# Moving the PSUM evacuation of the per-chunk token-major b operand from the Vector engine to the Scalar engine in the chunked RWKV-7 section

A Trainium2 kernel in raw Bass, reviewed for correctness before it was run.

## The reference

~~~python
import jax, jax.numpy as jnp
from jax import lax
import numpy as np
D_MODEL = 1024
BATCH = 1
SEQ = 1024
DEPTH = 1
DEC_BATCH = 8
DEC_SEQ = 8
PAST_LEN = 2048
PAGE_SIZE = 128
HEAD_DIM = 64
N_RWKV_HEADS = 8
RWKV_WIDTH = N_RWKV_HEADS * HEAD_DIM
N_Q_HEADS = 8
N_KV_HEADS = 2
GROUP = N_Q_HEADS // N_KV_HEADS
ATT_WIDTH = N_Q_HEADS * HEAD_DIM
KV_WIDTH = N_KV_HEADS * HEAD_DIM
MIX_WIDTH = RWKV_WIDTH + ATT_WIDTH
DECAY_LORA = 64
AAA_LORA = 64
GATE_LORA = 128
RWKV_COLS = 3 * RWKV_WIDTH + DECAY_LORA + AAA_LORA + GATE_LORA
IN_COLS = RWKV_COLS + ATT_WIDTH + 2 * KV_WIDTH
RWKV_SPLITS = (RWKV_WIDTH, 2 * RWKV_WIDTH, 3 * RWKV_WIDTH,
               3 * RWKV_WIDTH + DECAY_LORA, 3 * RWKV_WIDTH + DECAY_LORA + AAA_LORA)
WINDOW = 128
ROPE_THETA = 500000.0
ROPE_DIM = HEAD_DIM // 4
D_FF = 2816
N_ADA = 9
NORM_EPS = 1e-5
LNX_EPS = 64e-5
NEG_INF = -1e30
kernel_name = 'hymba_rwkv7_swa_sink_macaron_adaln_step'
def rms_norm(x, g):
    xf = x.astype(jnp.float32)
    y = xf * lax.rsqrt(jnp.mean(xf * xf, axis=-1, keepdims=True) + NORM_EPS)
    return (y * g.astype(jnp.float32)).astype(x.dtype)
def modulate(x, g, shift, scale):
    return rms_norm(x, g) * (1 + scale) + shift
def swiglu(h, w_gu, w_down):
    gate, up = jnp.split(h @ w_gu, 2, axis=-1)
    return (jax.nn.silu(gate) * up) @ w_down
def partial_rope(x, pos):
    inv_freq = ROPE_THETA ** (-jnp.arange(0, ROPE_DIM, 2, dtype=jnp.float32) / ROPE_DIM)
    ang = pos.astype(jnp.float32)[:, None] * inv_freq[None, :]
    cos, sin = jnp.cos(ang)[:, None, :], jnp.sin(ang)[:, None, :]
    xr = x[..., :ROPE_DIM].astype(jnp.float32)
    x1, x2 = xr[..., :ROPE_DIM // 2], xr[..., ROPE_DIM // 2:]
    rot = jnp.concatenate([x1 * cos - x2 * sin, x2 * cos + x1 * sin], axis=-1)
    return jnp.concatenate([rot.astype(x.dtype), x[..., ROPE_DIM:]], axis=-1)
def window_mask(q_pos, k_pos):
    qp, kp = q_pos[..., :, None], k_pos[..., None, :]
    return (kp <= qp) & (qp - kp < WINDOW) & (kp >= 0)
def sink_attention(q, k, v, mask, sinks):
    s = jnp.einsum('...qhgd,...khd->...hgqk', q.astype(jnp.float32), k.astype(jnp.float32)) * (HEAD_DIM ** -0.5)
    s = jnp.where(mask, s, NEG_INF)
    sink = sinks.astype(jnp.float32).reshape(N_KV_HEADS, GROUP, 1, 1)
    m = jnp.maximum(jnp.max(s, axis=-1, keepdims=True), sink)
    p = jnp.exp(s - m)
    p = p / (jnp.sum(p, axis=-1, keepdims=True) + jnp.exp(sink - m))
    o = jnp.einsum('...hgqk,...khd->...qhgd', p, v.astype(jnp.float32))
    return o.astype(v.dtype)
def swa_prompt(q, k, v, sinks):
    B, S = q.shape[:2]
    nb = S // WINDOW
    qb = q.reshape(B, nb, WINDOW, N_KV_HEADS, GROUP, HEAD_DIM)
    kb = k.reshape(B, nb, WINDOW, N_KV_HEADS, HEAD_DIM)
    vb = v.reshape(B, nb, WINDOW, N_KV_HEADS, HEAD_DIM)
    def with_prev(t):
        prev = jnp.pad(t[:, :-1], ((0, 0), (1, 0), (0, 0), (0, 0), (0, 0)))
        return jnp.concatenate([prev, t], axis=2)
    blk = jnp.arange(nb)[:, None] * WINDOW
    q_pos = blk + jnp.arange(WINDOW)[None, :]
    k_pos = blk - WINDOW + jnp.arange(2 * WINDOW)[None, :]
    mask = window_mask(q_pos, k_pos)[None, :, None, None]
    o = sink_attention(qb, with_prev(kb), with_prev(vb), mask, sinks)
    return o.reshape(B, S, ATT_WIDTH), k[:, -WINDOW:], v[:, -WINDOW:]
def swa_sample(q, k, v, k_buf, v_buf, pos0, sinks):
    B, T = q.shape[:2]
    kk = jnp.concatenate([k_buf.astype(k.dtype), k], axis=1)
    vv = jnp.concatenate([v_buf.astype(v.dtype), v], axis=1)
    q_pos = pos0 + jnp.arange(T)
    k_pos = jnp.concatenate([pos0 - WINDOW + jnp.arange(WINDOW), q_pos])
    mask = window_mask(q_pos, k_pos)[None, None, None]
    o = sink_attention(q.reshape(B, T, N_KV_HEADS, GROUP, HEAD_DIM), kk, vv, mask, sinks)
    return o.reshape(B, T, ATT_WIDTH), kk[:, -WINDOW:], vv[:, -WINDOW:]
def wkv7_step(S, inp):
    r, d, k, v, a, b = inp
    sa = jnp.einsum('bhij,bhj->bhi', S, a)
    S = S * d[:, :, None, :] + sa[..., None] * b[:, :, None, :] + v[..., None] * k[:, :, None, :]
    return S, jnp.einsum('bhij,bhj->bhi', S, r)
def rwkv7_heads(u, u_prev, S0, lw):
    f32 = jnp.float32
    B, T, _ = u.shape
    u_shift = jnp.concatenate([u_prev[:, None, :].astype(u.dtype), u[:, :-1]], axis=1)
    z = u + (u_shift - u) * lw['mu_shift']
    r, k, v, zw, za, zg = jnp.split(z, RWKV_SPLITS, axis=-1)
    w_log = -jax.nn.softplus(-(lw['rwkv_w0'] + jnp.tanh(zw) @ lw['rwkv_w2'])) - 0.5
    decay = jnp.exp(-jnp.exp(w_log.astype(f32)))
    a = jax.nn.sigmoid(lw['rwkv_a0'] + za @ lw['rwkv_a2'])
    g = jax.nn.sigmoid(zg) @ lw['rwkv_g2']
    heads = lambda t: t.astype(f32).reshape(B, T, N_RWKV_HEADS, HEAD_DIM)
    kk = heads(k * lw['rwkv_k_k'])
    kk = kk * lax.rsqrt(jnp.maximum(jnp.sum(kk * kk, axis=-1, keepdims=True), 1e-24))
    k = k * (1 + (a - 1) * lw['rwkv_k_a'])
    rh, kh, vh, ah, dh = heads(r), heads(k), heads(v), heads(a), heads(decay)
    seq = tuple(t.transpose(1, 0, 2, 3) for t in (rh, dh, kh, vh, -kk, kk * ah))
    S_new, o = lax.scan(wkv7_step, S0.astype(f32), seq)
    o = o.transpose(1, 0, 2, 3)
    mu = jnp.mean(o, axis=-1, keepdims=True)
    var = jnp.mean(jnp.square(o - mu), axis=-1, keepdims=True)
    o = ((o - mu) * lax.rsqrt(var + LNX_EPS)).reshape(B, T, RWKV_WIDTH)
    o = o * lw['ln_x_w'].astype(f32) + lw['ln_x_b'].astype(f32)
    bonus = jnp.sum(rh * kh * lw['rwkv_r_k'].astype(f32), axis=-1, keepdims=True) * vh
    o = (o + bonus.reshape(B, T, RWKV_WIDTH)) * g.astype(f32)
    return o.astype(u.dtype), S_new
def parallel_heads(h, u_prev, S0, k_buf, v_buf, pos0, lw):
    B, T, _ = h.shape
    proj = h @ lw['w_in']
    u = proj[..., :RWKV_COLS]
    q, k, v = jnp.split(proj[..., RWKV_COLS:], (ATT_WIDTH, ATT_WIDTH + KV_WIDTH), axis=-1)
    rwkv_out, S_new = rwkv7_heads(u, u_prev, S0, lw)
    pos = pos0 + jnp.arange(T)
    q = partial_rope(q.reshape(B, T, N_Q_HEADS, HEAD_DIM), pos)
    k = partial_rope(k.reshape(B, T, N_KV_HEADS, HEAD_DIM), pos)
    v = v.reshape(B, T, N_KV_HEADS, HEAD_DIM)
    if k_buf is None:
        att_out, k_new, v_new = swa_prompt(q, k, v, lw['attn_sinks'])
    else:
        att_out, k_new, v_new = swa_sample(q, k, v, k_buf, v_buf, pos0, lw['attn_sinks'])
    out = jnp.concatenate([rwkv_out, att_out], axis=-1) @ lw['w_out']
    return out, (S_new, u[:, -1], k_new, v_new)
def decoder_layer(x, c, S0, u_prev, k_buf, v_buf, pos0, lw):
    mods = (jax.nn.silu(c) @ lw['w_ada'] + lw['b_ada']).reshape(c.shape[0], N_ADA, 1, D_MODEL)
    sh1, sc1, gt1, sh2, sc2, gt2, sh3, sc3, gt3 = [mods[:, i] for i in range(N_ADA)]
    x = x + 0.5 * gt1 * swiglu(modulate(x, lw['norm_ffn1'], sh1, sc1), lw['ffn1_w_gu'], lw['ffn1_w_down'])
    m, st = parallel_heads(modulate(x, lw['norm_mix'], sh2, sc2), u_prev, S0, k_buf, v_buf, pos0, lw)
    x = x + gt2 * m
    x = x + 0.5 * gt3 * swiglu(modulate(x, lw['norm_ffn2'], sh3, sc3), lw['ffn2_w_gu'], lw['ffn2_w_down'])
    return x, st
def setup_inputs(seed: int = 0) -> dict:
    key = jax.random.key(seed)
    ks = iter(jax.random.split(key, 40))
    nrm = lambda shape, s: jax.random.normal(next(ks), shape, jnp.float32) * s
    uni = lambda shape, lo, hi: jax.random.uniform(next(ks), shape, jnp.float32, lo, hi)
    L = DEPTH
    return {
        'x_prompt': nrm((BATCH, SEQ, D_MODEL), 1.0),
        'x_sample': nrm((DEC_BATCH, DEC_SEQ, D_MODEL), 1.0),
        'c_prompt': nrm((BATCH, D_MODEL), 1.0),
        'c_sample': nrm((DEC_BATCH, D_MODEL), 1.0),
        'state_wkv': nrm((L, DEC_BATCH, N_RWKV_HEADS, HEAD_DIM, HEAD_DIM), 0.3),
        'state_shift': nrm((L, DEC_BATCH, RWKV_COLS), 1.0),
        'cache_k': nrm((L, DEC_BATCH, WINDOW, N_KV_HEADS, HEAD_DIM), 1.0),
        'cache_v': nrm((L, DEC_BATCH, WINDOW, N_KV_HEADS, HEAD_DIM), 1.0),
        'w_ada': nrm((L, D_MODEL, N_ADA * D_MODEL), 0.5 * D_MODEL ** -0.5),
        'b_ada': nrm((L, N_ADA * D_MODEL), 0.02),
        'norm_ffn1': 1.0 + nrm((L, D_MODEL), 0.02),
        'ffn1_w_gu': nrm((L, D_MODEL, 2 * D_FF), D_MODEL ** -0.5),
        'ffn1_w_down': nrm((L, D_FF, D_MODEL), D_FF ** -0.5),
        'norm_mix': 1.0 + nrm((L, D_MODEL), 0.02),
        'w_in': nrm((L, D_MODEL, IN_COLS), D_MODEL ** -0.5),
        'mu_shift': uni((L, RWKV_COLS), 0.0, 1.0),
        'rwkv_w0': uni((L, RWKV_WIDTH), -5.0, 0.0),
        'rwkv_w2': nrm((L, DECAY_LORA, RWKV_WIDTH), 0.5 * DECAY_LORA ** -0.5),
        'rwkv_a0': nrm((L, RWKV_WIDTH), 0.5),
        'rwkv_a2': nrm((L, AAA_LORA, RWKV_WIDTH), 0.5 * AAA_LORA ** -0.5),
        'rwkv_g2': nrm((L, GATE_LORA, RWKV_WIDTH), GATE_LORA ** -0.5),
        'rwkv_k_k': 0.85 + nrm((L, RWKV_WIDTH), 0.02),
        'rwkv_k_a': 1.0 + nrm((L, RWKV_WIDTH), 0.02),
        'rwkv_r_k': nrm((L, N_RWKV_HEADS, HEAD_DIM), 0.1),
        'ln_x_w': 1.0 + nrm((L, RWKV_WIDTH), 0.02),
        'ln_x_b': nrm((L, RWKV_WIDTH), 0.02),
        'attn_sinks': nrm((L, N_Q_HEADS), 1.0),
        'w_out': nrm((L, MIX_WIDTH, D_MODEL), MIX_WIDTH ** -0.5),
        'norm_ffn2': 1.0 + nrm((L, D_MODEL), 0.02),
        'ffn2_w_gu': nrm((L, D_MODEL, 2 * D_FF), D_MODEL ** -0.5),
        'ffn2_w_down': nrm((L, D_FF, D_MODEL), D_FF ** -0.5),
        'norm_final': 1.0 + nrm((D_MODEL,), 0.02),
    }
def reference(x_prompt, x_sample, c_prompt, c_sample, state_wkv, state_shift, cache_k, cache_v,
              w_ada, b_ada, norm_ffn1, ffn1_w_gu, ffn1_w_down, norm_mix, w_in, mu_shift,
              rwkv_w0, rwkv_w2, rwkv_a0, rwkv_a2, rwkv_g2, rwkv_k_k, rwkv_k_a, rwkv_r_k,
              ln_x_w, ln_x_b, attn_sinks, w_out, norm_ffn2, ffn2_w_gu, ffn2_w_down, norm_final):
    xp, xs = x_prompt, x_sample
    bp = x_prompt.shape[0]
    p_states, s_states = [], []
    for l in range(DEPTH):
        lw = {'w_ada': w_ada[l], 'b_ada': b_ada[l], 'norm_ffn1': norm_ffn1[l],
              'ffn1_w_gu': ffn1_w_gu[l], 'ffn1_w_down': ffn1_w_down[l], 'norm_mix': norm_mix[l],
              'w_in': w_in[l], 'mu_shift': mu_shift[l], 'rwkv_w0': rwkv_w0[l], 'rwkv_w2': rwkv_w2[l],
              'rwkv_a0': rwkv_a0[l], 'rwkv_a2': rwkv_a2[l], 'rwkv_g2': rwkv_g2[l],
              'rwkv_k_k': rwkv_k_k[l], 'rwkv_k_a': rwkv_k_a[l], 'rwkv_r_k': rwkv_r_k[l],
              'ln_x_w': ln_x_w[l], 'ln_x_b': ln_x_b[l], 'attn_sinks': attn_sinks[l],
              'w_out': w_out[l], 'norm_ffn2': norm_ffn2[l], 'ffn2_w_gu': ffn2_w_gu[l],
              'ffn2_w_down': ffn2_w_down[l]}
        S0_p = jnp.zeros((bp, N_RWKV_HEADS, HEAD_DIM, HEAD_DIM), jnp.float32)
        u0_p = jnp.zeros((bp, RWKV_COLS), xp.dtype)
        xp, st_p = decoder_layer(xp, c_prompt, S0_p, u0_p, None, None, 0, lw)
        xs, st_s = decoder_layer(xs, c_sample, state_wkv[l], state_shift[l], cache_k[l], cache_v[l], PAST_LEN, lw)
        p_states.append(st_p)
        s_states.append(st_s)
    y_prompt = rms_norm(xp, norm_final)
    y_sample = rms_norm(xs, norm_final)
    prompt_wkv = jnp.stack([st[0] for st in p_states])
    prompt_shift = jnp.stack([st[1] for st in p_states])
    prompt_k = jnp.stack([st[2] for st in p_states])
    prompt_v = jnp.stack([st[3] for st in p_states])
    sample_wkv = jnp.stack([st[0] for st in s_states])
    sample_shift = jnp.stack([st[1] for st in s_states])
    sample_k = jnp.stack([st[2] for st in s_states])
    sample_v = jnp.stack([st[3] for st in s_states])
    return (y_prompt, y_sample, prompt_wkv, prompt_shift, prompt_k, prompt_v,
            sample_wkv, sample_shift, sample_k, sample_v)
_drawn_inputs = setup_inputs
def setup_inputs(seed=0):
    import zlib
    import numpy as np
    out = dict(_drawn_inputs(seed))
    spreads = {}
    factors = {'norm_ffn1': 8.0,
     'ln_x_w': 182.015,
     'ln_x_b': 183.311,
     'attn_sinks': 200.0,
     'norm_ffn2': 22.336,
     'norm_final': 23.459,
     'rwkv_r_k': 8.0}
    for name, (base, spread) in spreads.items():
        noise = np.random.default_rng([zlib.crc32(name.encode()), seed]).standard_normal(out[name].shape)
        drawn = base * np.exp(spread * noise) if base else spread * noise
        out[name] = __import__('jax').numpy.asarray(drawn.astype(out[name].dtype))
    for name, factor in factors.items():
        out[name] = (out[name] * factor).astype(out[name].dtype)
    return out
~~~

## The kernel before

This version passed the check below.

Parts that the change does not touch are left out, as marked.

~~~python
from contextlib import ExitStack
import numpy as np
import concourse.bass as bass
from concourse import mybir
F32 = mybir.dt.float32
F32R = mybir.dt.float32r
ALU = mybir.AluOpType
ACT = mybir.ActivationFunctionType
AX = mybir.AxisListType
P = 128
D = 1024
KD = D // P
NP_TOK = 1024
NSEQ = 8
TSEQ = 8
NS_TOK = NSEQ * TSEQ
T = NP_TOK + NS_TOK
D_FF = 2816
N_ADA = 9
HD = 64
RW = 512
PAIRS = RW // P
U_COLS = 1792
UC = U_COLS // P
WINDOW = 128
EPS = 1e-5
LNX_EPS = 64e-5
TILES = [(0, 384), (384, 352), (736, 352)]
TW = 384
NT = len(TILES)
LEVELS = (1, 2, 4, 8, 16, 32)
ROWS1 = [("b_ada", N_ADA * KD), ("norm_ffn1", KD), ("norm_mix", KD), ("norm_ffn2", KD)]
NORM_OF = {1: "norm_ffn1", 4: "norm_mix", 7: "norm_ffn2"}
# ... lines 34 to 43 left out
BASE = 16512
KB = 1024
TB = T * 4
CONST_AT = BASE
X_AT = BASE + 17 * KB
HH_AT = X_AT + KD * TB
HL_AT = HH_AT + KD * TB
WT_AT = HL_AT + KD * TB
ACT_AT = WT_AT + 64 * KB
TMP_AT = ACT_AT + 4 * TB
END = 229368
SLOT = 1536
UTILES = [(0, 384), (384, 384), (768, 320)]
TW_U = 384
KEPT_AT = WT_AT + 60 * KB + 25088
def up32(n):
    return (n + 31) // 32 * 32
def make_constants():
# ... lines 62 to 76 left out
    for m in LEVELS:
        t, s = lo[:, None] // m, lo[None, :] // m
        out[f"lev{m}"] = blk & (t % 2 == 1) & (s == t - 1)
    out["lev1T"] = out["lev1"].T
    for name in [f"lev{m}" for m in LEVELS] + ["lev1T", "ident"]:
        out[f"{name}_folded"] = out[name][:, 0:HD] + out[name][:, HD:P]
# ... lines 83 to 102 left out
def rope_tables():
    pos = np.concatenate([np.arange(NP_TOK), np.tile(2048 + np.arange(TSEQ), NSEQ)]).astype(np.float32)
# ... lines 105 to 112 left out
CONST = make_constants()
CONST_COL = {}
# ... lines 115 to 118 left out
NCONST = _at
class Core:
    def __init__(self, nc, dram, ctx):
        self.nc, self.dram, self.ctx = nc, dram, ctx
        self.phase_sems = []
        self.banks = [ctx.enter_context(nc.psum_tensor(f"banks{i}", [P, 2, 512], F32)) for i in range(4)]
# ... lines 125 to 164 left out
    def sem(self, name):
        sem = self.nc.alloc_semaphore(name)
# ... lines 167 to 409 left out
class Inputs:
    NX = NP_TOK // P + 1
# ... lines 412 to 551 left out
OUT_WHOLE = 5
OUT_ORDER = [(n, t) for n in range(OUT_WHOLE) for t in range(NT)] + [(n, t) for t in range(NT) for n in range(OUT_WHOLE, KD)]
class OutWeights:
    SPLITS = (43520, 24 * KB, 32 * KB, 51712)
# ... lines 556 to 571 left out
class Outputs:
    TOKENS = [(0, 128), (128, 128), (256, 128), (384, 128), (512, 128), (640, 96), (736, 128), (864, 128), (992, 96)]
    SETS = [0, 1, 0, 1, 0, 2, 1, 0, 2]
    LAST = 6
# ... lines 576 to 682 left out
LOW, HIGH = range(0, KD // 2), range(KD // 2, KD)
FIRST_ORDER = [(t, c) for t, chunks in ((0, LOW), (1, LOW), (0, HIGH), (1, HIGH), (2, LOW), (2, HIGH)) for c in chunks]
def ffn(k, name, w_gu, w_down, i_shift):
# ... lines 686 to 688 left out
    FC = 2
    NGRP = D_FF // P // FC
    NU = FC * NT
    ND = KD * NT
# ... lines 693 to 721 left out
    else:
# ... lines 723 to 725 left out
        NOUT = len(OUT_ORDER)
        outputs = Outputs(k)
    LATE = range(1, 4) if first else range(1, 1)
# ... lines 729 to 1249 left out
QKV_AT = X_AT
R1_AT = X_AT + 6 * TB
U_AT = WT_AT
R2_AT = U_AT + 60 * KB
GATE_AT = R2_AT + TB + 4 * RW + 4 * PAIRS * P
WIN_ORDER = [14, 15, 16, 17, 18, 19, 12, 13, 4, 5, 6, 7, 0, 1, 2, 3, 8, 9, 10, 11]
N_QKV = 6
U_SLOTS = NT * (len(WIN_ORDER) - N_QKV)
ATT_UNITS = [(b, cp) for b in range(NP_TOK // WINDOW) for cp in range(2)]
SAMPLE = 6
ATT_UNITS.insert(SAMPLE, (None, None))
NA = len(ATT_UNITS)
NK = WINDOW + TSEQ
UNITS = [(t, m) for t in range(len(UTILES)) for m in range(PAIRS)]
NU = len(UNITS)
# ... lines 1265 to 1276 left out
def rwkv_keys(k, win, u_last, max_done, ss_done, t_done, o_done, kk_ready, last_done):
    d = k.dram
    C = float(np.exp(-0.5))
# ... lines 1280 to 1290 left out
    KEEP_FROM = NP_TOK - TW_U
    KEEP0 = [0 if a < UTILES[-1][0] else a - KEEP_FROM for a, n in UTILES]
    NT_U = len(UTILES)
# ... lines 1294 to 1304 left out
    BACK_BANKS = (2, 3, 4, 6)
    BACK_AT = {1: (0, 1, 2), 2: (3, 4), 3: (5, 6, 7), 4: (8, 9), 5: (10, 11)}
# ... lines 1307 to 1495 left out
def input_projection(k):
# ... lines 1497 to 1529 left out
    LAST = 2 * NA + 2
    NC = len(WIN_ORDER)
    NR = NSEQ * UC
    TAIL = NP_TOK - TILES[2][0]
# ... lines 1534 to 1907 left out
                    r = slice(32 * t, 32 * t + 8)
                    ins = dve.tensor_scalar(k.kk_rows[r, 0:n], bank_t[0][r, 0:n], 1e-24, None, ALU.max)
                ins.then_inc(ss_done, 1)
            def rope(c):
                if c == 0:
                    dve.wait_ge(tab_in, 32)
                dve.wait_ge(rot_in[c % 2], 64 * (c // 2 + 1))
                dve.tensor_tensor(rot[c % 2][:], rot[c % 2][:], sin[:], ALU.mult)
                dve.tensor_tensor(k.qkv[:, c], k.qkv[:, c], cos[:], ALU.mult)
                dve.drain()
                dve.tensor_tensor(k.qkv[:, c], k.qkv[:, c], rot[c % 2][:], ALU.add).then_inc(roped, 1)
            def masked(u):
                (b, cp), j = ATT_UNITS[u], u % 2
                sink, mask = sinks(u), k.c("mask_s" if b is None else "mask_p")
                dve.wait_ge(s_mm, u + 1)
                if u == 0:
                    dve.wait_ge(rows_done, 1)
                if u >= 2:
                    dve.wait_ge(t_mm, u - 1)
                for i in range(4):
                    c, h = i // 2, i % 2
                    dve.tensor_tensor_reduce(prob[j][:, c, h, keys(b)], bank_s[h][:, score_part(u, c)], mask[:, keys(b)], 1.0,
                                             sink[:, i:i + 1], ALU.add, ALU.max, k.mx[j][:, i:i + 1])
                dve.drain()
                dve.tensor_tensor(k.es[j], sink, k.mx[j], ALU.subtract)
                dve.tensor_scalar(k.neg_mx[j], k.mx[j], -1.0, None, ALU.mult).then_inc(max_done, 1)
            def normalised(u):
                b, j = ATT_UNITS[u][0], u % 2
                dve.wait_ge(exp_done, u + 1)
                dve.tensor_tensor(k.sums[j], k.sums[j], k.es[j], ALU.add)
                dve.drain()
                dve.reciprocal(k.sums[j], k.sums[j])
                dve.drain()
                for i in range(4):
                    p = prob[j][:, i // 2, i % 2, keys(b)]
                    ins = dve.tensor_scalar(p, p, k.sums[j][:, i:i + 1], None, ALU.mult)
                ins.then_inc(norm_done, 1)
            norm.inverse(dve, 2)
            norm.scaled(dve, 2, False)
            dve.tensor_scalar(k.one_mu, k.par2[:, AT2["mu_shift"]:AT2["mu_shift"] + UC], -1.0, 1.0, ALU.mult, ALU.add)
            dve.tensor_scalar(k.one_ka, k.par2[:, AT2["rwkv_k_a"]:AT2["rwkv_k_a"] + PAIRS], -1.0, 1.0, ALU.mult, ALU.add)
            dve.memset(k.kk_rows[:], 1.0)
            dve.wait_ge(prev_mm, 1)
            dve.tensor_copy(k.prev[:], k.psum[7][:, 0:NR])
            dve.drain().then_inc(prev_done, 1)
            for n in range(NC):
                if n >= N_QKV:
                    for t in range(NT):
                        s = slot(n, t)
                        add_previous(n, t)
                        if s % 2 == 1 and s // 2 < NA:
                            masked(s // 2)
                            normalised(s // 2)
                        if s == LAST + 3:
                            key_norms()
                        if s == LAST + 4:
                            dve.wait_ge(root_done, 1)
                            dve.reciprocal(k.kk_rows[0:72, :], k.kk_rows[0:72, :]).then_inc(kk_ready, 1)
                if n + 2 < NC:
                    head(n + 2)
                if 1 <= n <= 5:
                    rope(n - 1)
            keys_vector(dve)
LOCAL_LEVELS = LEVELS[1:]
LOCAL_LAST = f"t{LOCAL_LEVELS[-1]}"
LATE_EARLY = ((16, 2), (32, 4))
LOCAL_PE = ["gram_b", "gram_k", "gram_a", "tok"] + [step for m in LOCAL_LEVELS for step in (f"x{m}", f"turn{m // 2}", f"t{m}")]
LOCAL_DVE = ["mask_b", "mask_k", "level1"] + [f"{s}{m}" for m in LOCAL_LEVELS for s in ("x", "t")]
TURNS = len(LOCAL_LEVELS)
SEQ_PE = ["w", "u", "s", "o"]
SEQ_ACT = ["w", "u", "o"]
HALVES = (slice(0, HD), slice(HD, P))
NCHUNK = NP_TOK // HD
def count(steps, done, name):
    return len(steps) * done + steps.index(name) + 1
class ChunkSet:
    def __init__(self, k, n, at):
        self.mb = k.at(f"mb{n}", at, [P, 2, PAIRS, HD])
        self.mk = k.at(f"mk{n}", at + 2 * KB, [P, 2, PAIRS, HD])
        self.vk_tok = k.at(f"vk_tok{n}", at + 4 * KB, [P, 2, PAIRS, HD])
        self.b_tok = k.at(f"b_tok{n}", at + 6 * KB, [P, PAIRS, HD])
        self.tt = k.at(f"tt{n}", at + 7 * KB, [P, PAIRS, HD])
        self.v_tok, self.k_tok = self.vk_tok[:, 0], self.vk_tok[:, 1]
class Local:
    def __init__(self, k, s, at):
        self.s = s
        self.t = k.at(f"t{s}", at, [P, PAIRS, HD])
        self.t_pairs = self.t[:].rearrange("p (g e) j -> p g e j", e=2)
        self.x = {m: k.at(f"x{s}_{m}", at + KB if m == 2 else X_AT + 18 * TB + 8 * KB + KB * (4 * s + LOCAL_LEVELS.index(m) - 1),
                          [P, PAIRS, HD]) for m in LOCAL_LEVELS}
        self.bank = [k.psum[2 * s + n] for n in range(2)]
        self.pair = k.banks[s]
        self.turn_bank = k.psum[5 - s]
        self.pe, self.dve, self.tok, self.turned = (
            k.sem(f"local{s}_{n}") for n in ("pe_steps", "dve_steps", "tok_done", "turned"))
def half(bank, n):
    return bank[:, 256 * n:256 * n + 256].rearrange("p (m j) -> p m j", m=PAIRS)
def by_kind(bank):
    return bank[:].rearrange("p (g m j) -> p g m j", g=2, m=PAIRS)
def heads_mm(pe, out, lhs, rhs, start=True, stop=True):
    for m in range(PAIRS):
        for r in HALVES:
            ins = pe.matmul(out[r, m], lhs[r, m], rhs[r, m], start=start and m == 0, stop=stop and m == PAIRS - 1)
    return ins
def heads_both(pe, straight, cross):
    (out, lhs, rhs, start, stop), (out_x, lhs_x, rhs_x, start_x, stop_x, done_x) = straight, cross
    for m in range(PAIRS):
        for r in HALVES:
            ins = pe.matmul(out[r, m], lhs[r, m], rhs[r, m], start=start and m == 0, stop=stop and m == PAIRS - 1)
        for r, other in zip(HALVES, reversed(HALVES)):
            ins_x = pe.matmul(out_x[other, m], lhs_x[r, m], rhs_x[r, m], start=start_x and m == 0, stop=stop_x and m == PAIRS - 1)
    if done_x is not None:
        ins_x.then_inc(done_x, 1)
    return ins
QUADRANTS = ((0, 0), (1, 1), (0, 1), (1, 0))
def by_pair(t):
    return t.rearrange("p (g e) j -> p g e j", e=2)
def by_row(t):
    return t.rearrange("p (r g) j -> p r g j", r=2)
def quarter(pair, q):
    return pair[:].rearrange("p b (g q j) -> p b g q j", g=2, j=HD)[:, :, :, q]
def quarter_columns(pair, q):
    return pair[:].rearrange("p b (g q j) -> p (b g) q j", g=2, j=HD)[:, :, q]
def pairs_to_rows(pe, pair, lhs, rhs, start=True, stop=True, crossed=False):
    out = quarter(pair, 0)
    for g in range(2):
        for h, e in QUADRANTS:
            ins = pe.matmul(out[HALVES[e], 1 - h if crossed else h, g], lhs[HALVES[h], g, e], rhs[HALVES[h], g, e],
                            start=start and g == 0, stop=stop and g == 1)
    return ins
def rows_to_pairs(pe, pair, lhs, rhs):
    out = quarter(pair, 1)
    for g in range(2):
        for e, r in QUADRANTS:
            ins = pe.matmul(out[HALVES[r], e, g], lhs[HALVES[e], r, g], rhs[HALVES[e], r, g], start=g == 0, stop=g == 1)
# ... lines 2043 to 2045 left out
FINISH = [(t, m) for m in reversed(range(PAIRS)) for t in range(2)] + [(2, m) for m in reversed(range(PAIRS))]
FTILES = [(0, 384), (384, 384), (768, 256)]
FSAMPLE = len(FINISH)
FEARLY = 2 * PAIRS
SAMPLE_CHUNK = NCHUNK
SAMPLE_LEVELS = (2, 4)
def rwkv_heads(k):
    d = k.dram
    region_b = X_AT + 22 * TB
    slots = [U_AT + j * TB for j in range(UC)]
    sets = [ChunkSet(k, n, R2_AT + 8 * KB * n) for n in range(3)] + [ChunkSet(k, 3, region_b)]
    streams = [Local(k, s, R2_AT + 24 * KB + 2 * KB * s) for s in range(2)]
    state, w_new, u_new = (k.at(n, slots[12] + KB * j, [P, PAIRS, HD]) for j, n in enumerate(("state", "w_new", "u_new")))
# ... lines 2059 to 2070 left out
    NI = NCHUNK // 2
    NE = NP_TOK // HD
# ... lines 2073 to 2089 left out
    SROWS = slice(96, 104)
# ... lines 2091 to 2124 left out
    with k.nc.Block() as block:
        @block.gpsimd
        def _(pool):
# ... lines 2128 to 2138 left out
            for m in range(PAIRS):
                pool.wait_ge(state_done, 2 * m + 1)
                pool.tensor_tensor(k.bon[:, m], k.bon[:, m], k.u[:, 8 + m], ALU.mult).then_inc(bonus_full, 1)
            pool.wait_ge(streams[0].pe, count(LOCAL_PE, NI, "tok"))
            pool.memset(a_pad[:], 0.0)
            pool.drain()
# ... lines 2145 to 2181 left out
        def _(pe):
            ident = k.c("ident")
            eye = k.c("ident_folded").unsqueeze(1).broadcast_to([P, PAIRS, HD])
            def grams(st, c):
                n = c // 2
                if n >= 1:
                    pe.wait_ge(st.dve, count(LOCAL_DVE, n - 1, LOCAL_LAST))
                b, kk = b_of(c), k_of(c)
                ar = a_and_r[:, :, 0:PAIRS, HD * c:HD * c + HD].rearrange("p g m j -> p m g j")
# ... lines 2191 to 2196 left out
            def turns(st, c):
                n = c // 2
                if c == SAMPLE_CHUNK:
                    pe.wait_ge(ends_done, 1)
                    pe.wait_ge(st.dve, count(LOCAL_DVE, n, "mask_b"))
                    heads_mm(pe, half(st.bank[0], 0), a_of(c), b_of(c))
                    heads_mm(pe, half(st.bank[0], 1), b_end, eye).then_inc(st.pe, 1)
                    pe.wait_ge(st.dve, count(LOCAL_DVE, n, "mask_k"))
                    heads_mm(pe, half(st.bank[1], 0), v_of(c), eye)
                    heads_mm(pe, half(st.bank[1], 1), k_end, eye).then_inc(st.pe, 1)
                    return
                pe.wait_ge(st.dve, count(LOCAL_DVE, n, "mask_k"))
                heads_both(pe, (half(st.bank[0], 0), a_of(c), b_of(c), True, True), (half(st.bank[1], 0), v_of(c), eye, True, True, None))
                heads_both(pe, (half(st.bank[0], 1), b_of(c), eye, True, True), (half(st.bank[1], 1), k_of(c), eye, True, True, st.pe)).then_inc(st.pe, 1)
            def x_step(st, c, m):
                n = c // 2
                if m == 2:
                    pe.wait_ge(st.tok, n + 1)
                pe.wait_ge(st.dve, count(LOCAL_DVE, n, "level1" if m == 2 else f"t{m // 2}"))
                pairs_to_rows(pe, st.pair, by_pair(sets[c % 4].mb[:, 0]), st.t_pairs).then_inc(st.pe, 1)
            def turn_step(st):
                for g in range(2):
# ... lines 2219 to 2221 left out
            def t_step(st, c, m):
                pe.wait_ge(st.dve, count(LOCAL_DVE, c // 2, f"x{m}"))
                pe.wait_ge(st.turned, TURNS * (c // 2) + LOCAL_LEVELS.index(m) + 1)
                if f"t{m}" == last_step(c):
                    ins = heads_mm(pe, half(st.bank[0], 0), st.x[m], sets[c % 4].tt[:])
                else:
                    ins = rows_to_pairs(pe, st.pair, by_row(sets[c % 4].tt[:]), by_row(st.x[m][:]))
                ins.then_inc(st.pe, 1)
            def value_w(c):
                cs = sets[c % 4]
                pairs_to_rows(pe, wu, by_pair(cs.mk[:, 0]), by_pair(cs.v_tok), True, False, crossed=True).then_inc(w_begun, 1)
            def seq_w(c):
                if c == 0:
# ... lines 2235 to 2239 left out
            def read_of_state(c):
                cs = sets[c % 4]
                if c:
                    pe.wait_ge(state_done, c)
                    pe.wait_ge(seq_act, count(SEQ_ACT, c - 1, "o"))
                heads_both(pe, (o_ps, state[:], r_of(c), True, False),
                           (s_ps, cs.k_tok, cs.v_tok, True, False, s_begun)).then_inc(o_begun, 1)
            def seq_u(c):
                pe.wait_ge(seq_act, count(SEQ_ACT, c, "w"))
                if c < NCHUNK:
                    pe.wait_ge(streams[c % 2].dve, count(LOCAL_DVE, c // 2, LOCAL_LAST))
                rows_to_pairs(pe, wu, by_row(sets[c % 4].tt[:]), by_row(w_new[:])).then_inc(seq_pe, 1)
            def seq_s(c):
                cs = sets[c % 4]
                pe.wait_ge(seq_act, count(SEQ_ACT, c, "u"))
                pe.wait_ge(s_begun, c + 1)
                pe.wait_ge(o_begun, c + 1)
                heads_both(pe, (s_ps, cs.b_tok, u_new, False, True),
                           (o_ps, cs.v_tok, cs.mk[:, 1], False, False, o_valued)).then_inc(seq_pe, 1)
            def seq_o(c):
                pe.wait_ge(o_valued, c + 1)
                heads_mm(pe, o_ps, u_new[:], sets[c % 4].mb[:, 1], False, True).then_inc(seq_pe, 1)
            def free_of(c, name):
                pe.wait_ge(seq_act, count(SEQ_ACT, c, name))
            def state_in(m):
                if m == 0:
                    pe.wait_ge(s_rows_in, 16 * 2 * PAIRS)
                    pe.wait_ge(streams[0].dve, count(LOCAL_DVE, NI, last_step(SAMPLE_CHUNK)))
                if m >= 2:
                    pe.wait_ge(s_state_in, m - 1)
# ... lines 2270 to 2274 left out
            def sample_w():
                cs = sets[0]
                pe.wait_ge(s_state_in, PAIRS)
                pe.wait_ge(pad_done, 1)
                pe.wait_ge(seq_act, count(SEQ_ACT, NCHUNK - 1, "o"))
                pairs_to_rows(pe, wu, by_pair(cs.mk[:, 0]), by_pair(cs.v_tok), True, False)
                for s in range(NSEQ):
                    ins = pairs_to_rows(pe, wu, by_pair(a_pad[:, :, s]), by_pair(s_state[:, :, s]), False, s == NSEQ - 1)
                ins.then_inc(s_w, 1)
            def sample_o_start():
                cs = sets[0]
                heads_mm(pe, o_ps, cs.v_tok, cs.mk[:, 1], True, False)
                for s in range(NSEQ):
                    at = slice(TSEQ * s, TSEQ * s + TSEQ)
                    heads_mm(pe, o_ps[:, :, at], s_state[:, :, s], r_of(SAMPLE_CHUNK)[:, :, at], False, False)
            def sample_u():
                pe.wait_ge(s_w_new, 1)
                rows_to_pairs(pe, wu, by_row(sets[0].tt[:]), by_row(w_new[:])).then_inc(s_u, 1)
            def sample_o_end():
                pe.wait_ge(s_u_new, 1)
                heads_mm(pe, o_ps, u_new[:], sets[0].mb[:, 1], False, True).then_inc(s_o, 1)
            def sample_state(m):
                cs, out = sets[0], k.psum[m % 2]
                if m == 0:
                    pe.wait_ge(decays_done, 1)
# ... lines 2300 to 2304 left out
                for r in HALVES:
                    pe.matmul(out[r, :], cs.v_tok[r, m], four_banks(k_seq, m)[r], start=True, stop=False)
                for r in HALVES:
                    pe.matmul(out[r, :], u_new[r, m], four_banks(b_seq, m)[r], start=False, stop=False)
# ... lines 2309 to 2313 left out
            def mean(i):
                if i < 2:
                    pe.wait_ge(streams[1].dve, count(LOCAL_DVE, NI - 1, LOCAL_LAST))
                else:
                    pe.wait_ge(f_dev, i - 1)
# ... lines 2319 to 2390 left out
                    if q >= 0:
                        (seq_s if lower == 2 else seq_o)(q)
                    if b >= 0:
                        t_step(late, b, upper)
                    t_step(early, c, lower)
            c = NCHUNK - 1
            value_w(c)
            seq_w(c)
            mean(0)
            mean(1)
            read_of_state(c)
            seq_u(c)
            mean(2)
            mean(3)
            seq_s(c)
            mean(4)
            seq_o(c)
            mean(5)
            mean(6)
            mean(7)
            state_in(0)
            state_in(1)
            for i in range(FEARLY):
                sums(i)
            state_in(2)
            state_in(3)
            sample_w()
            for i in range(FEARLY, FSAMPLE):
                mean(i)
            sample_u()
            sample_o_start()
            for i in range(FEARLY, FSAMPLE):
                sums(i)
            sample_o_end()
            for j in range(FSAMPLE // 2):
                back(2 * j)
                back(2 * j + 1)
                if j:
                    gate(2 * j - 1)
                gate(2 * j)
                if j == 0:
                    sample_mean()
                if j == 2:
                    sample_sums()
                if j == 3:
                    sample_back()
                if j < PAIRS:
                    sample_state(j)
            gate(FSAMPLE - 1)
            pe.wait_ge(s_back_done, PAIRS)
            for m in range(PAIRS):
                ins = pe.transpose(k.psum[1][0:HD, P * m:P * m + P], state[:, m], ident)
            ins.then_inc(wkv_turned, 1)
        @block.vector
        def _(dve):
            def causal(c):
                name = "causal_s" if c == SAMPLE_CHUNK else "causal"
                return k.c(name).rearrange("p (g j) -> p g j", g=2).unsqueeze(2).broadcast_to([P, 2, PAIRS, HD])
            def folded(name):
                return k.c(f"{name}_folded").unsqueeze(1).broadcast_to([P, PAIRS, HD])
            def mask_b(st, c):
                dve.wait_ge(st.pe, count(LOCAL_PE, c // 2, "gram_b"))
                dve.tensor_tensor(sets[c % 4].mb[:], by_kind(st.bank[0]), causal(c), ALU.mult).then_inc(st.dve, 1)
            def mask_k(st, c):
                dve.wait_ge(st.pe, count(LOCAL_PE, c // 2, "gram_k"))
                dve.tensor_tensor(sets[c % 4].mk[:], by_kind(st.bank[1]), causal(c), ALU.mult).then_inc(st.dve, 1)
            def level1(st, c):
                n, cs = c // 2, sets[c % 4]
                dve.wait_ge(st.pe, count(LOCAL_PE, n, "gram_a"))
                dve.tensor_tensor(st.t[:], half(st.bank[0], 0), folded("lev1"), ALU.mult)
                dve.tensor_copy(cs.b_tok[:], half(st.bank[0], 1))
                dve.drain()
                dve.tensor_tensor(st.t[:], st.t[:], folded("ident"), ALU.add).then_inc(st.dve, 1)
            def x_step(st, c, m):
                dve.wait_ge(st.pe, count(LOCAL_PE, c // 2, f"x{m}"))
                x, product, keep = (blocks(t, m) for t in (st.x[m][:], quarter_columns(st.pair, 0), folded(f"lev{m}")))
                dve.tensor_tensor(x, product, keep, ALU.mult).then_inc(st.dve, 1)
            def t_step(st, c, m):
                dve.wait_ge(st.pe, count(LOCAL_PE, c // 2, f"t{m}"))
                if f"t{m}" == last_step(c):
                    tt = blocks(sets[c % 4].tt[:], m, 1)
                    dve.tensor_tensor(tt, tt, blocks(half(st.bank[0], 0), m, 1), ALU.add).then_inc(st.dve, 1)
                else:
                    t, added = st.t_pairs, quarter(st.pair, 1).rearrange("p e g j -> p g e j")
                    dve.tensor_tensor(t, t, added, ALU.add).then_inc(st.dve, 1)
            def new_state(c):
                dve.wait_ge(seq_pe, count(SEQ_PE, c, "s"))
                dve.tensor_tensor(state[:], state[:], s_ps, ALU.add)
                dve.drain()
                dve.tensor_tensor(state[:], state[:], k.p_end[:, :, c:c + 1].broadcast_to([P, PAIRS, HD]), ALU.mult
                                  ).then_inc(state_done, 1)
            def deviation(i):
                dve.wait_ge(f_mean, i + 1)
                o = tokens(k.u, i)
                dve.tensor_tensor(o, o, work_bank(i)[:, 0:unit(i)[2]], ALU.subtract).then_inc(f_dev, 1)
            def variance(group):
                dve.wait_ge(f_sum, FSAMPLE if group else FEARLY)
                if not group:
                    dve.wait_ge(state_zero, 2)
                for r, n in [(slice(64, 72), 256)] if group else [(slice(0, 8), 384), (slice(32, 40), 384)]:
                    ins = dve.tensor_scalar(rows[r, 0:n], bank_rows[r, 0:n], 1.0 / HD, LNX_EPS, ALU.mult, ALU.add)
                ins.then_inc(f_var, 1)
            def inverse(group):
                r, n = ((slice(0, 40), 384), (slice(64, 72), 256))[group]
                dve.wait_ge(f_root, group + 1)
                dve.reciprocal(rows[r, 0:n], rows[r, 0:n]).then_inc(f_inv, 1)
            def scaled(i):
                dve.wait_ge(f_back, i + 1)
                m, a, n, _ = unit(i)
                o = tokens(k.u, i)
                dve.scalar_tensor_tensor(o, o, k.p2("ln_x_w", m), work_bank(i)[:, 0:n], ALU.mult, ALU.mult).then_inc(f_scaled, 1)
            def gated(i):
                dve.wait_ge(f_bonus, i + 1)
                dve.wait_ge(f_gate, i + 1)
                o = tokens(k.u, i)
                dve.tensor_tensor(o, o, gate_bank(i)[:, 0:unit(i)[2]], ALU.mult).then_inc(f_out, 1)
            def masked(tokens_major, out, done):
                for m in range(PAIRS):
                    ins = dve.tensor_tensor(out[:, m], tokens_major[:, m].unsqueeze(1).broadcast_to([P, NSEQ, HD]),
                                            k.c("seq_of").unsqueeze(2).broadcast_to([P, NSEQ, HD]), ALU.mult)
                ins.then_inc(done, 1)
            def sample_norm(step):
                o = sample(k.u)
                if step == "dev":
                    dve.wait_ge(n_mean, 1)
                    dve.tensor_tensor(o, o, half(bank_smp, 0), ALU.subtract).then_inc(n_dev, 1)
                elif step == "var":
                    dve.wait_ge(n_sum, 1)
                    dve.tensor_scalar(rows[SROWS, 0:HD], bank_rows[SROWS, 0:HD], 1.0 / HD, LNX_EPS, ALU.mult, ALU.add
                                      ).then_inc(n_var, 1)
                elif step == "inverse":
                    dve.wait_ge(n_root, 1)
                    dve.reciprocal(rows[SROWS, 0:HD], rows[SROWS, 0:HD]).then_inc(n_inv, 1)
                elif step == "scaled":
                    dve.wait_ge(n_back, 1)
                    dve.tensor_tensor(o, o, half(bank_smp, 1), ALU.mult)
                    dve.drain()
                    dve.tensor_tensor(o, o, per_pair("ln_x_w"), ALU.mult).then_inc(n_scaled, 1)
                else:
                    dve.wait_ge(n_bonus, 1)
                    dve.tensor_tensor(o, o, half(bank_smp, 0), ALU.mult).then_inc(n_out, 1)
            dve.wait_ge(state_zero, 1)
            for c in range(NCHUNK + 1):
                b, q = c - 1, c - 2
                early, late = streams[c % 2], streams[1 - c % 2]
                mask_b(early, c)
                if b >= 0:
                    x_step(late, b, 8)
                mask_k(early, c)
                if b >= 0:
                    t_step(late, b, 8)
                level1(early, c)
                for upper, lower in LATE_EARLY:
                    if b >= 0:
                        x_step(late, b, upper)
                    x_step(early, c, lower)
                    if q >= 0 and lower == 4:
                        new_state(q)
                    if b >= 0:
                        t_step(late, b, upper)
                    t_step(early, c, lower)
            for i in range(4):
                deviation(i)
            new_state(NCHUNK - 1)
            for i in range(4, FEARLY):
                deviation(i)
            dve.wait_ge(streams[0].tok, NI + 1)
            masked(sets[0].k_tok, k_seq, kseq_done)
            variance(0)
            for i in range(FEARLY, FSAMPLE):
                deviation(i)
            inverse(0)
            masked(sets[0].b_tok[:], b_seq, bseq_done)
            variance(1)
            at_unit = {3: "dev", 5: "var", 6: "inverse", 8: "scaled", 10: "gated"}
            for i in range(FSAMPLE):
                if i == FEARLY - 2:
                    inverse(1)
                scaled(i)
                if i >= 2:
                    gated(i - 2)
                if i in at_unit:
                    sample_norm(at_unit[i])
            gated(FSAMPLE - 2)
            gated(FSAMPLE - 1)
        @block.scalar
        def _(act):
            def tok(st, c):
                act.wait_ge(st.pe, count(LOCAL_PE, c // 2, "tok"))
                act.copy(sets[c % 4].vk_tok[:], by_kind(st.bank[1])).then_inc(st.tok, 1)
            def turned(st, c, m):
                act.wait_ge(st.pe, count(LOCAL_PE, c // 2, f"turn{m}"))
                act.copy(sets[c % 4].tt[:].rearrange("p (r g) j -> p g r j", r=2),
                         st.turn_bank.rearrange("p (g q r j) -> p g q r j", g=2, q=2, r=2)[:, :, 1]).then_inc(st.turned, 1)
            def seq_w(c):
                act.wait_ge(seq_pe, count(SEQ_PE, c, "w"))
                act.copy(w_new[:], quarter_columns(wu, 0)).then_inc(seq_act, 1)
            def u_copy():
                return act.copy(u_new[:].rearrange("p (g e) j -> p e g j", e=2), quarter(wu, 1))
            def seq_u(c):
                act.wait_ge(seq_pe, count(SEQ_PE, c, "u"))
                u_copy().then_inc(seq_act, 1)
            def seq_o(c):
                act.wait_ge(seq_pe, count(SEQ_PE, c, "o"))
                act.copy(r_of(c), o_ps).then_inc(seq_act, 1)
            def square(i):
                act.wait_ge(f_dev, i + 1)
                if i >= 4:
                    act.wait_ge(f_sum, i - 3)
                act.activation(sq_of(i), tokens(k.u, i), ACT.Square).then_inc(f_sq, 1)
            def root(group):
                r, n = ((slice(0, 40), 384), (slice(64, 72), 256))[group]
                act.wait_ge(f_var, group + 1)
                act.activation(rows[r, 0:n], rows[r, 0:n], ACT.Sqrt).then_inc(f_root, 1)
            def high(i):
                act.wait_ge(f_out, i + 1)
                act.copy(tokens(k.hh, i), tokens(k.u, i)).then_inc(f_hi, 1)
            def state_in(m):
                act.wait_ge(s_turned, m + 1)
                act.copy(four_banks(s_state, m), k.psum[m % 2][:]).then_inc(s_state_in, 1)
            def state_out(m):
                act.wait_ge(s_back, m + 1)
                act.copy(four_banks(out_rows, m), k.psum[m % 2][:]).then_inc(s_back_done, 1)
            def high_part(c):
                act.copy(k.hh[:, 4 + c], k.qkv[:, c]).then_inc(att_hi, 1)
            for c in range(NCHUNK + 1):
                b, q = c - 1, c - 2
                early, late = streams[c % 2], streams[1 - c % 2]
                if b >= 0:
                    turned(late, b, 4)
                if q >= 0:
                    seq_w(q)
                tok(early, c)
                if q >= 0:
                    seq_u(q)
                for upper, lower in LATE_EARLY:
                    if b >= 0:
                        turned(late, b, upper // 2)
                    turned(early, c, lower // 2)
                if q >= 0:
                    seq_o(q)
                if NCHUNK - PAIRS <= c < NCHUNK:
                    m = c - (NCHUNK - PAIRS)
                    act.wait_ge(bonus_full, m + 1)
                    act.activation(k.bon[:, m], k.bon[:, m], ACT.Identity, bias=k.p2("ln_x_b", m), scale=1.0).then_inc(bias_done, 1)
            c = NCHUNK - 1
            seq_w(c)
            square(0)
            seq_u(c)
            square(1)
            square(2)
            square(3)
            high_part(0)
            seq_o(c)
            high_part(1)
            act.wait_ge(pad_done, 1)
            high_part(2)
# ... lines 2648 to 2685 left out
        def _(sp):
# ... lines 2687 to 2691 left out
            sp.dma_start(g2[:], d["rwkv_g2"][0]).then_inc(g2_in, 16)
            sp.wait_ge(streams[0].dve, count(LOCAL_DVE, NI, last_step(SAMPLE_CHUNK)))
            wo.load(sp, 1, 1, wo.raw[1])
            sp.wait_ge(s_turned, PAIRS)
# ... lines 2696 to 2704 left out
OUTS = [("y_prompt", [1, NP_TOK, D]), ("y_sample", [NSEQ, TSEQ, D]), ("prompt_wkv", [1, 1, 8, HD, HD]),
# ... lines 2706 to 2716 left out
def kernel(**inputs):
# ... lines 2718 to 2723 left out
    for name, value in given.items():
        a = np.ascontiguousarray(value)
        arrays[f"in_{name}"] = a
        dram[name] = nc.dram_tensor(f"in_{name}", a.shape, mybir.dt.from_np(a.dtype), kind="ExternalInput").ap()
    for name, shape in OUTS:
        dram[name] = nc.dram_tensor(f"out_{name}", shape, F32, kind="ExternalOutput").ap()
    dram["x_spill"] = nc.dram_tensor("x_spill", [P, KD, T], F32, kind="Internal").ap()
# ... lines 2731 to 2734 left out
~~~

## The change

The per-chunk copy of `b_tok` out of PSUM leaves the Vector engine, which carries the triangular-inverse chain, and joins the Scalar engine's `tok` step beside the `vk_tok` copy. A new Vector step, `gram_a_read`, marks when the Vector engine has finished with its half of the shared bank, so the two engines do not read that bank together. `st.tok` now fires after both Scalar copies, so the existing waits on it cover `b_tok` as well.

~~~diff
--- before.py
+++ after.py
@@ -1971,9 +1971,9 @@
 LOCAL_LEVELS = LEVELS[1:]
 LOCAL_LAST = f"t{LOCAL_LEVELS[-1]}"
 LATE_EARLY = ((16, 2), (32, 4))
 LOCAL_PE = ["gram_b", "gram_k", "gram_a", "tok"] + [step for m in LOCAL_LEVELS for step in (f"x{m}", f"turn{m // 2}", f"t{m}")]
-LOCAL_DVE = ["mask_b", "mask_k", "level1"] + [f"{s}{m}" for m in LOCAL_LEVELS for s in ("x", "t")]
+LOCAL_DVE = ["mask_b", "mask_k", "gram_a_read", "level1"] + [f"{s}{m}" for m in LOCAL_LEVELS for s in ("x", "t")]
 TURNS = len(LOCAL_LEVELS)
 SEQ_PE = ["w", "u", "s", "o"]
 SEQ_ACT = ["w", "u", "o"]
 HALVES = (slice(0, HD), slice(HD, P))
@@ -2454,12 +2454,10 @@
             def mask_k(st, c):
                 dve.wait_ge(st.pe, count(LOCAL_PE, c // 2, "gram_k"))
                 dve.tensor_tensor(sets[c % 4].mk[:], by_kind(st.bank[1]), causal(c), ALU.mult).then_inc(st.dve, 1)
             def level1(st, c):
-                n, cs = c // 2, sets[c % 4]
-                dve.wait_ge(st.pe, count(LOCAL_PE, n, "gram_a"))
-                dve.tensor_tensor(st.t[:], half(st.bank[0], 0), folded("lev1"), ALU.mult)
-                dve.tensor_copy(cs.b_tok[:], half(st.bank[0], 1))
+                dve.wait_ge(st.pe, count(LOCAL_PE, c // 2, "gram_a"))
+                dve.tensor_tensor(st.t[:], half(st.bank[0], 0), folded("lev1"), ALU.mult).then_inc(st.dve, 1)
                 dve.drain()
                 dve.tensor_tensor(st.t[:], st.t[:], folded("ident"), ALU.add).then_inc(st.dve, 1)
             def x_step(st, c, m):
                 dve.wait_ge(st.pe, count(LOCAL_PE, c // 2, f"x{m}"))
@@ -2576,9 +2574,11 @@
         @block.scalar
         def _(act):
             def tok(st, c):
                 act.wait_ge(st.pe, count(LOCAL_PE, c // 2, "tok"))
-                act.copy(sets[c % 4].vk_tok[:], by_kind(st.bank[1])).then_inc(st.tok, 1)
+                act.copy(sets[c % 4].vk_tok[:], by_kind(st.bank[1]))
+                act.wait_ge(st.dve, count(LOCAL_DVE, c // 2, "gram_a_read"))
+                act.copy(sets[c % 4].b_tok[:], half(st.bank[0], 1)).then_inc(st.tok, 1)
             def turned(st, c, m):
                 act.wait_ge(st.pe, count(LOCAL_PE, c // 2, f"turn{m}"))
                 act.copy(sets[c % 4].tt[:].rearrange("p (r g) j -> p g r j", r=2),
                          st.turn_bank.rearrange("p (g q r j) -> p g q r j", g=2, q=2, r=2)[:, :, 1]).then_inc(st.turned, 1)
~~~

## The check

The check is the build for the chip, then a run in the instruction-level simulator with its race detector on. The run must end, and the outputs must be finite and agree with the reference within bounds. The ways it can end:

A. it passes
B. a data race: two accesses to the same memory (SBUF, PSUM or DRAM) that nothing orders, a PSUM bank conflict among them
C. a semaphore race: a wait that different increments can meet, or an increment or clear that is not ordered with a wait and can change what the wait sees
D. deadlock or hang: instructions wait on each other for ever, whether the build finds the cycle, the simulator stops, or the run times out
E. NaN or inf turns up in an output or on the way
F. wrong values: finite, but they differ from the reference by more than the check allows
G. a read of memory that was never written or still holds another tile's data, or an access out of bounds
H. the build refuses the kernel: no space, an operand or instruction that the hardware rules do not allow, or a check of the builder such as low-precision accumulation
I. the chip stops the program with an error

## The review, before the run

**PSUM bank `st.bank[0]`.** PE writes half 0 (a·b) and half 1 (b turned). DVE reads half 0 in `level1`, and ACT now reads half 1. The Trainium skill's PSUM page says two engines reading one bank and quadrant at once collide, even at disjoint columns, so order is required here.
- It is present. The DVE read carries `.then_inc(st.dve, 1)` as `gram_a_read`, and ACT issues `act.wait_ge(st.dve, count(LOCAL_DVE, c // 2, "gram_a_read"))` before its copy.
- After that, DVE touches only SBUF (`st.t` plus ident) and the other stream's pair. It next reads this pair at x2.
- PE's next write to the pair is x2, which waits `pe.wait_ge(st.tok, n + 1)`. That increment now sits on the `b_tok` copy, so both ACT reads come first.

**Is half 1 written when ACT reads it?** ACT waits for PE's "tok", which follows "gram_a" in `LOCAL_PE`. In `heads_both` the straight group's last matmul precedes the crossed group's last one, so gram_a increments first. The sample chunk issues the two groups in sequence.

**`vk_tok` has lost its own increment.** It is covered by the next ACT copy, which completes in order on the same engine. The passing version relies on the same pattern on DVE, for example the loop in `variance` with one `ins.then_inc`.

**Readers of `b_tok`.**
- `seq_s(c)` on PE runs after x2(c) in PE order, and x2(c) waited on `st.tok`.
- `masked(sets[0].b_tok[:], b_seq, bseq_done)` on DVE follows `dve.wait_ge(streams[0].tok, NI + 1)`. Stream 0 runs chunks 0, 2, …, 16, which gives 9 increments against NI + 1 = 9.

**Reuse of `b_tok`.** Set `c % 4` was last read by `seq_s(c-4)`, issued in trip c-2 and so before PE's tok(c). The new ACT write also happens after `gram_a_read`, the operation just before the old DVE write. Any protection that write had from earlier users of the memory still holds.

**Counts.** `LOCAL_DVE` grows from 13 to 14 entries, and all visible waits go through `count`. DVE increments per chunk run mask_b, mask_k, gram_a_read, level1, x2, t2, x4, t4, then x8 to t32 on the next trip, matching the list. For n = 8, gram_a_read is 14·8 + 3 = 115 and t4 is 120. The sample chunk stops at t4, and its waits name `last_step(SAMPLE_CHUNK)`. `st.tok` still rises by one per chunk.

**`level1` on DVE.** The first write of `st.t`, the drain and the second operation keep their order. PE reads `st.t` only after "level1", not after the new step.

**Deadlock: the place that deserves the least trust.** ACT's tok(c) now waits for DVE to pass `t_step(late, b, 8)` and reach level1(c).
- That t8 needs PE's t8(b), which needs x8 from DVE and `turned(late, b, 4)`. ACT issues that `turned` earlier in the same trip, before tok.
- PE's seq_u(q) needs ACT's seq_w(q), also before tok. `read_of_state(q)` needs new_state(q-1) and seq_o(q-1) from the previous trip.
- The first PE wait on something ACT does after tok is on its `seq_u(q)`, in the `LATE_EARLY` loop. The top of that loop is left out, but x16(late) needs DVE's t8, so PE's t8 should come before the loop.
- The waits on tok(c) itself (PE x2, then DVE x2) come after level1 in DVE order. No cycle appears, in the first trip (b < 0) or the sample trip either.

**Later reuse of banks 0 and 1.** `state_in(0)` waits on stream 0's t4 for chunk 16, which follows x2 and therefore `st.tok`.

**Shapes and numerics.** Source and destination are both [128, 4, 64]. It is a plain copy through the same kind of ACT copy as `vk_tok`, with the same matmul order and PSUM written-bits.

Chances: A 0.93, B 0.025, C 0.005, D 0.02, E 0.003, F 0.007, G 0.003, H 0.005, I 0.002.
Forecast: A

## The result

The version passed the check. It also gave the right result on a Trainium2 chip.

## An earlier try

An earlier version of this change failed with a data race:

~~~text
PsumBankConflict: PSUM bank conflict (core 0): Activation READ(banks0) and the earlier DVE READ(banks0) both use PSUM bank 0, partitions 0-31, and nothing orders them: the earlier instruction is DVE instruction #1271 and engine Activation is only synchronized with DVE instructions through #1270. Two engines may not access one 2048-byte PSUM bank within the same 32-partition quadrant at the same time, reads included and whether or not their bytes overlap (here partitions 0-127 on DVE and 0-127 on Activation): the bank is one single-ported RAM per partition and the hardware does not arbitrate. On trn2 the NEFF runs to completion and NRT reports TRAINIUM_NC_ERROR_TYPE_PSUM_COLLISION (NRT_EXEC_COMPLETED_WITH_ERR, code 1004), a colliding read can return corrupted data and a colliding Activation or DVE write is mostly dropped; measured for every pairing of a PE write, an Activation read or write and a DVE read or write in one block, clean across quadrants and across banks. Order the two with a semaphore wait, or put them on different banks. (neuron-cc's scheduler fences such pairs, in a pass concourse does not run; Tile serializes the accesses to each PSUM bank.)
[cut]
~~~

From that version to this one:

~~~diff
--- before.py
+++ after.py
@@ -1966,33 +1966,34 @@
                 if n + 2 < NC:
                     head(n + 2)
                 if 1 <= n <= 5:
                     rope(n - 1)
             keys_vector(dve)
 LOCAL_LEVELS = LEVELS[1:]
 LOCAL_LAST = f"t{LOCAL_LEVELS[-1]}"
 LATE_EARLY = ((16, 2), (32, 4))
 LOCAL_PE = ["gram_b", "gram_k", "gram_a", "tok"] + [step for m in LOCAL_LEVELS for step in (f"x{m}", f"turn{m // 2}", f"t{m}")]
-LOCAL_DVE = ["mask_b", "mask_k", "level1"] + [f"{s}{m}" for m in LOCAL_LEVELS for s in ("x", "t")]
+LOCAL_DVE = ["mask_b", "mask_k", "gram_a_read", "level1"] + [f"{s}{m}" for m in LOCAL_LEVELS for s in ("x", "t")]
 TURNS = len(LOCAL_LEVELS)
 SEQ_PE = ["w", "u", "s", "o"]
 SEQ_ACT = ["w", "u", "o"]
 HALVES = (slice(0, HD), slice(HD, P))
 NCHUNK = NP_TOK // HD
 def count(steps, done, name):
     return len(steps) * done + steps.index(name) + 1
 class ChunkSet:
     def __init__(self, k, n, at):
         self.mb = k.at(f"mb{n}", at, [P, 2, PAIRS, HD])
         self.mk = k.at(f"mk{n}", at + 2 * KB, [P, 2, PAIRS, HD])
-        self.tok = k.at(f"tok{n}", at + 4 * KB, [P, 3, PAIRS, HD])
+        self.vk_tok = k.at(f"vk_tok{n}", at + 4 * KB, [P, 2, PAIRS, HD])
+        self.b_tok = k.at(f"b_tok{n}", at + 6 * KB, [P, PAIRS, HD])
         self.tt = k.at(f"tt{n}", at + 7 * KB, [P, PAIRS, HD])
-        self.b_tok, self.v_tok, self.k_tok = (self.tok[:, i] for i in range(3))
+        self.v_tok, self.k_tok = self.vk_tok[:, 0], self.vk_tok[:, 1]
 class Local:
     def __init__(self, k, s, at):
         self.s = s
         self.t = k.at(f"t{s}", at, [P, PAIRS, HD])
         self.t_pairs = self.t[:].rearrange("p (g e) j -> p g e j", e=2)
         self.x = {m: k.at(f"x{s}_{m}", at + KB if m == 2 else X_AT + 18 * TB + 8 * KB + KB * (4 * s + LOCAL_LEVELS.index(m) - 1),
                           [P, PAIRS, HD]) for m in LOCAL_LEVELS}
         self.bank = [k.psum[2 * s + n] for n in range(2)]
         self.pair = k.banks[s]
@@ -2449,19 +2450,19 @@
                 return k.c(f"{name}_folded").unsqueeze(1).broadcast_to([P, PAIRS, HD])
             def mask_b(st, c):
                 dve.wait_ge(st.pe, count(LOCAL_PE, c // 2, "gram_b"))
                 dve.tensor_tensor(sets[c % 4].mb[:], by_kind(st.bank[0]), causal(c), ALU.mult).then_inc(st.dve, 1)
             def mask_k(st, c):
                 dve.wait_ge(st.pe, count(LOCAL_PE, c // 2, "gram_k"))
                 dve.tensor_tensor(sets[c % 4].mk[:], by_kind(st.bank[1]), causal(c), ALU.mult).then_inc(st.dve, 1)
             def level1(st, c):
                 dve.wait_ge(st.pe, count(LOCAL_PE, c // 2, "gram_a"))
-                dve.tensor_tensor(st.t[:], half(st.bank[0], 0), folded("lev1"), ALU.mult)
+                dve.tensor_tensor(st.t[:], half(st.bank[0], 0), folded("lev1"), ALU.mult).then_inc(st.dve, 1)
                 dve.drain()
                 dve.tensor_tensor(st.t[:], st.t[:], folded("ident"), ALU.add).then_inc(st.dve, 1)
             def x_step(st, c, m):
                 dve.wait_ge(st.pe, count(LOCAL_PE, c // 2, f"x{m}"))
                 x, product, keep = (blocks(t, m) for t in (st.x[m][:], quarter_columns(st.pair, 0), folded(f"lev{m}")))
                 dve.tensor_tensor(x, product, keep, ALU.mult).then_inc(st.dve, 1)
             def t_step(st, c, m):
                 dve.wait_ge(st.pe, count(LOCAL_PE, c // 2, f"t{m}"))
                 if f"t{m}" == last_step(c):
@@ -2551,37 +2552,38 @@
             new_state(NCHUNK - 1)
             for i in range(4, FEARLY):
                 deviation(i)
             dve.wait_ge(streams[0].tok, NI + 1)
             masked(sets[0].k_tok, k_seq, kseq_done)
             variance(0)
             for i in range(FEARLY, FSAMPLE):
                 deviation(i)
             inverse(0)
-            masked(sets[0].b_tok, b_seq, bseq_done)
+            masked(sets[0].b_tok[:], b_seq, bseq_done)
             variance(1)
             at_unit = {3: "dev", 5: "var", 6: "inverse", 8: "scaled", 10: "gated"}
             for i in range(FSAMPLE):
                 if i == FEARLY - 2:
                     inverse(1)
                 scaled(i)
                 if i >= 2:
                     gated(i - 2)
                 if i in at_unit:
                     sample_norm(at_unit[i])
             gated(FSAMPLE - 2)
             gated(FSAMPLE - 1)
         @block.scalar
         def _(act):
             def tok(st, c):
                 act.wait_ge(st.pe, count(LOCAL_PE, c // 2, "tok"))
-                act.copy(sets[c % 4].tok[:].rearrange("p i m j -> p (i m j)"),
-                         st.pair[:].rearrange("p b n -> p (b n)")[:, 256:1024]).then_inc(st.tok, 1)
+                act.copy(sets[c % 4].vk_tok[:], by_kind(st.bank[1]))
+                act.wait_ge(st.dve, count(LOCAL_DVE, c // 2, "gram_a_read"))
+                act.copy(sets[c % 4].b_tok[:], half(st.bank[0], 1)).then_inc(st.tok, 1)
             def turned(st, c, m):
                 act.wait_ge(st.pe, count(LOCAL_PE, c // 2, f"turn{m}"))
                 act.copy(sets[c % 4].tt[:].rearrange("p (r g) j -> p g r j", r=2),
                          st.turn_bank.rearrange("p (g q r j) -> p g q r j", g=2, q=2, r=2)[:, :, 1]).then_inc(st.turned, 1)
             def seq_w(c):
                 act.wait_ge(seq_pe, count(SEQ_PE, c, "w"))
                 act.copy(w_new[:], quarter_columns(wu, 0)).then_inc(seq_act, 1)
             def u_copy():
                 return act.copy(u_new[:].rearrange("p (g e) j -> p e g j", e=2), quarter(wu, 1))
~~~

## Which parts matter

Each of these was run through the same check:

- the change without its part at lines 1975 to 1975 (from `LOCAL_DVE = ["mask_b", "mask_k", "level1"] + [f"{s}{m}" for m in LOCAL`) of the kernel before: was refused by the build ("ValueError: 'gram_a_read' is not in list /   line 2574, in rwkv_heads: @block.scalar /   line 2623, in _: tok(early, c)")
- the change without its part at lines 2458 to 2461 (from `n, cs = c // 2, sets[c % 4]`) of the kernel before: deadlocked ("DeadlockException: Deadlock detected! / simulate(): machine quiescent with 67 timeline(s) still parked — deadlock: /   core 0 I-12375: parked on SemWait { wait: SyncWait { sync_type: semaphore, id: 100, ant_name: Some("local0_pe_steps"), wait_mode: sem_ge_imm, wait_value: Some(5), wait_reg: None }, receive_overhead_ns: 7 }")
- the change without its part at lines 2580 to 2580 (from `act.copy(sets[c % 4].vk_tok[:], by_kind(st.bank[1])).then_inc(st.tok, `) of the kernel before: read memory that it had not written, or went out of bounds ("RuntimeError: Attempt to read data for sbuf tensor b_tok0_7968 (id: 124) accessed memory that's potentially conflicting with /   - w2a2_4231 (line 161, ")

## Why

**The shared bank.** The earlier try decides this place. Its single Scalar copy read columns 256:1024 of the pair, which is half 1 of `st.bank[0]` plus all of `st.bank[1]`, after waiting only for PE's "tok". The tool reported "Activation READ(banks0) and the earlier DVE READ(banks0)", ordered only through DVE #1270 while the read was #1271. That fits `level1`'s read of half 0. PE's "tok" step waits for `mask_k` on DVE but not for `level1`, so waiting on PE gave ACT no order against that read.

In this version the DVE read ends with `.then_inc(st.dve, 1)`. ACT issues `act.wait_ge(st.dve, count(LOCAL_DVE, c // 2, "gram_a_read"))` before it reads half 1. Disjoint columns would not have been enough, since the conflict is over the bank and quadrant. In the version before the change, `level1` on DVE read both halves of `st.bank[0]` and ACT's `tok` read just `st.bank[1]`, so this pair did not exist.

**The DVE counts.** `LOCAL_DVE` now has 14 entries, and `level1` makes two increments. For chunk 0 they run mask_b 1, mask_k 2, gram_a_read 3, level1 4.

The run that kept the longer list but restored the old `level1` deadlocked on `local0_pe_steps` at 5, which is x2 of stream 0's chunk 0.
- On DVE, `x_step` for x2 waits for that 5 and stands before its own increment, which would have been the fourth.
- On PE, `x_step` waits for "level1", value 4, and stands before the matmuls that raise the count to 5.
- The old `level1` had left DVE at 3, so each waited for the other.

The run with the old list was refused with "'gram_a_read' is not in list". The list and the increment must change together.

**Who writes `b_tok`.** The run without the new `tok` body failed with a read of `b_tok0_7968` over bytes tied to another tensor. With the DVE copy gone, ACT's second copy is the only writer in the code shown.

**Readers of `b_tok`.** `st.tok` now rises on the second ACT copy.
- PE's x2 waits for it with `pe.wait_ge(st.tok, n + 1)`, and `seq_s(c)` comes later in PE order.
- DVE waits with `dve.wait_ge(streams[0].tok, NI + 1)`. That is 9 against the 9 chunks 0, 2, …, 16 of stream 0.
- An increment on the first ACT copy would have let x2 write the bank while ACT still read it (not run).

**Reuse of the set.** `seq_s(c-4)` is the last reader of `b_tok` in set `c % 4` before chunk c (`seq_o(c-4)` still reads `mb` of that set after it). It is issued in trip c-2, ahead of PE's "tok" for c, and ACT waits for that step.

**No new cycle.** `turned(late, b, 4)` and `seq_w(q)` precede `tok(early, c)` in ACT's trip, so the work DVE needs before `level1` is already released. The completed run confirms it for all trips.

**Not settled.** The run without the `tok` part removed the copy and the wait together, so no run drops the wait alone from this exact version. The earlier try, with one wide copy, is the closest. The trip in which its conflict arose is not shown. Some PE lines at the top of the loop are left out, and no timing is given, so nothing shows whether the move made the kernel faster.

## On a chip

The Trainium skill's PSUM page says the hardware does not arbitrate a bank collision, and that a read near the edge of the overlap can be wrong without the error being raised, so one clean chip run would not by itself prove order. Here the order rests on the semaphore wait in the code, and the result shown is that the chip run also came out right. Whether the change saves time on the chip is not shown.

## The review in hindsight

The forecast was right. The deciding step was to ask who else reads `st.bank[0]` when ACT takes half 1, and to answer with the `gram_a_read` increment and the ACT wait. The earlier try shows that this was the live danger.

The count check was also the right one: 14 entries, two increments in `level1`, and 115 and 120 worked out for the sample chunk. The deadlocked run shows what a mismatch there costs.

The review gave "the place that deserves the least trust" to deadlock, and closed it by placing `turned` and `seq_w` ahead of `tok` on ACT. It said openly that the top of the PE loop was left out and that PE's t8 "should come before the loop". That is an inference rather than a line, and the pass is consistent with it. No run contradicted a step of the review. Its line that set `c % 4` was last read by `seq_s(c-4)` holds for `b_tok`, its subject there, but not for the whole set, since `seq_o(c-4)` reads `mb` later.

## What to carry to other kernels

When a PSUM read moves to another engine, list every engine that touches that bank and quadrant, reads included. Find a semaphore for each pair, because a wait on the producing matmul does not order two readers against each other. When a named step is added to a list that computes wait values, check that each round of the counter (here one chunk of a stream, spread over two trips) makes one increment per name, in list order, and that a round which stops short, like the sample chunk, is the last. When a copy gains a second part on the same engine, check that the completion increment sits on the last part and that the engine finishes the parts in order, as ACT does here; two DMAs need not finish in order, so there the last one's increment need not cover the first.
